# A change to a kernel

A Trainium2 kernel in raw Bass. Each change is traced through the code before it is run; then its result is given, and at the end why.

## The inputs

From the reference program:

~~~python
D_MODEL = 2048
BATCH = 1
SEQ = 256
DEPTH = 1
N_BRANCH = 4
BRANCH_W = 1024
POOL_W = BRANCH_W
POOL_WINDOWS = (2, 4, 8, 16)
POOL_GROUPS = len(POOL_WINDOWS)
POOL_GW = POOL_W // POOL_GROUPS
SGU_W = BRANCH_W
SGU_HEADS = 8
SGU_HD = SGU_W // SGU_HEADS
CHUNK = 128
N_Q_HEADS = 16
N_KV_HEADS = 2
Q_PER_KV = N_Q_HEADS // N_KV_HEADS
HEAD_DIM = 64
ATTN_W = N_Q_HEADS * HEAD_DIM
KV_W = N_KV_HEADS * HEAD_DIM
WINDOW = 128
BLOCK = 128
NUM_BUCKETS = 32
MAX_DISTANCE = 128
CONV_W = BRANCH_W
CONV_K = 31
ALPHA = (2 * DEPTH) ** 0.25
BETA = (8 * DEPTH) ** -0.25
LN_EPS = 1e-5
IN_SPLITS = (POOL_W, POOL_W,
             SGU_W, SGU_W, SGU_W,
             ATTN_W, KV_W, KV_W, ATTN_W,
             2 * CONV_W, CONV_W,
             N_BRANCH * D_MODEL)
D_IN = sum(IN_SPLITS)
SPLIT_POINTS = [int(p) for p in np.cumsum(IN_SPLITS)[:-1]]
MEM_LEN = 256
EPS = 1e-6
NEG = -1e30
BIG = 1e30
NSA_HEADS = 8
NSA_KV_HEADS = 2
NSA_GROUP = NSA_HEADS // NSA_KV_HEADS
NSA_DK = 128
def setup_inputs(seed=0):
    out = dict(first_inputs(seed))
    for name, value in second_inputs(seed + 1).items():
        if name != "x":
            out[name + "_2"] = value
    return out
def setup_inputs(seed=0):
    import zlib
    import numpy as np
    out = dict(_drawn_inputs(seed))
    spreads = {}
    factors = {'pool_scale': 5.426,
     'sgu_ln_g': 8.0,
     'sgu_ln_b': 8.0,
     'sgu_b': 4.556,
     'attn_sinks': 8.0,
     'rel_bias': 4.983,
     'conv_b': 8.0,
     'conv_ln_g': 6.306,
     'conv_ln_b': 6.868,
     'g_q_2': 3.012,
     'g_kc_2': 7.906,
     'g_ks_2': 5.666,
     'g_kw_2': 5.455,
     'b_gk_2': 3.682,
     'g_gla_out_2': 3.175,
     'g_cross_2': 8.0,
     'g_mem_2': 8.0,
     'g_cq_2': 8.0,
     'g_ck_2': 8.0,
     'g_ffn_2': 8.0}
    for name, (base, spread) in spreads.items():
        noise = np.random.default_rng([zlib.crc32(name.encode()), seed]).standard_normal(out[name].shape)
        drawn = base * np.exp(spread * noise) if base else spread * noise
        out[name] = jnp.asarray(drawn.astype(out[name].dtype))
    for name, factor in factors.items():
        out[name] = (out[name] * factor).astype(out[name].dtype)
    return out
~~~

## The kernel

This version passes the check below. Parts that the changes do not touch are left out, as marked.

~~~python
import math
from contextlib import ExitStack
import concourse.bass as bass
import numpy as np
from concourse import mybir
F32 = mybir.dt.float32
F32R = mybir.dt.float32r
BF16 = mybir.dt.bfloat16
ALU = mybir.AluOpType
ACT = mybir.ActivationFunctionType
AX = mybir.AxisListType.X
P = 128
# ... lines 13 to 19 left out
RMS_EPS = 1e-6
# ... lines 21 to 26 left out
    at, out = 0, {}
# ... lines 28 to 49 left out
AT = dict(
# ... lines 51 to 92 left out
        48402, 48414, 48501, 48502, 48502, 48514, 48714, 48902, 48914, 49200, 49201, 49600, 49601, 49602, 49614,
        49614, 49700, 50014, 50100, 50214, 50314, 50314, 50400, 50501, 50502, 50614, 50714],
# ... lines 95 to 115 stand in the diff
        self.value = {x: i + 1 for i, x in enumerate(names)}
    def up(self, name):
        self.n += 1
        assert self.value[name] == self.n, (name, self.n)
        return self.sem, 1
    def at(self, name):
        return self.sem, self.value[name]
# ... lines 123 to 125 left out
    def up(self):
        self.n += 1
        return self.sem, 1
# ... lines 129 to 133 left out
    def wait_ge(self, sem, value):
        if self.passed.get(sem.name, 0) < value:
            self.passed[sem.name] = value
            self.engine.wait_ge(sem, value)
class Ring:
    def __init__(self, tile, lo, n):
        self.tile, self.lo, self.n, self.next = tile, lo, n, 0
    def take(self, n):
        if self.next + n > self.n:
            self.next = 0
        a = self.lo + self.next
        self.next += n
        return self.tile[:, a:a + n]
# ... lines 147 to 159 left out
    def __init__(self, name, w, n, kts, op, kind, dst=None, after=(), rows=False, k0=0, flip=False, index=0):
        self.name, self.w, self.n, self.kts, self.op, self.kind = name, w, n, kts, op, kind
        self.dst, self.after, self.rows, self.k0, self.flip, self.index = dst, after, rows, k0, flip, index
# ... lines 163 to 171 left out
def body(nc, dr, out, ctx):
    def sem(name):
        return ctx.enter_context(nc.semaphore(name))
# ... lines 175 to 190 left out
    def at(reg, shape, dt=F32, off=0):
        count[0] += 1
        return nc.alloc_sbuf_tensor_at(f"t{count[0]}_{reg}", [P] + list(shape), dt, offset=where[reg] + int(off))
# ... lines 194 to 198 left out
    def par(name, a=0, b=None):
        lo, hi = PP[name]
        return pp[:, lo + a:(hi if b is None else lo + b)]
# ... lines 202 to 204 left out
    ident = con("ident")
    banks = [ctx.enter_context(nc.psum_tensor(f"ps{i}", [P, 512], F32)) for i in range(8)]
    st = at("st", [128])
    keepers = at("st", [8], off=512)
# ... lines 209 to 212 left out
    cqr = at("st", [8], off=576)
# ... lines 214 to 236 left out
    py = at("H0", [NT, 1024])
# ... lines 238 to 241 left out
    X = at("H0", [NT, D])
# ... lines 243 to 273 left out
    LP3 = at("Y1a", [16, P])
    o_nsa = at("Y0a", [NT, 1024])
    vc = at("Y0b", [2, P])
    Lc = at("R0", [240], off=7168)
    cqs = at("M0", [NT, 512])
    LX = at("Y0a", [8, 512])
    csq = at("H2", [8, P])
    cqT = at("M0", [NT, 512], off=4096)
    co = at("H3", [NT, 512])
    def attends_of(i):
        for t in range(NT):
# ... lines 285 to 290 left out
        made, o = {}, 0
# ... lines 292 to 304 left out
    def signals(thread, pe="", act="", dve=""):
        made = {}
        for engine, names in (("pe", pe), ("act", act), ("dve", dve)):
            names = names.split() if isinstance(names, str) else names
            if names:
                made[engine] = Marks(sem(f"s_{thread}_{engine}"), names)
        return made
# ... lines 312 to 315 left out
    dve_step = Steps(sem("s_dve_step"))
# ... lines 317 to 348 left out
    pre_s = signals("pre", "", [f"{x}{h}" for h in range(4) for x in ("p", "w0.", "w1.", "w2.")],
                    [f"{x}{h}" for h in range(4) for x in ("d", "p", "d0.", "w0.", "d1.", "w1.", "d2.", "w2.")])
    gn_s = signals("gn", "", each(4, "root"), each(4, "var", "x"))
    nsa_s = [signals(f"nsa{i}", each(6, "scores", "turned", "product"), each(6, "exp", "copy"),
                     each(6, "biased", "max", "out")) for i in range(2)]
# ... lines 354 to 361 stand in the diff
    z_s = signals("z", turned(*range(0, 44, 2)), turned(*range(0, 44, 2)), turned(*range(0, 44, 2)))
    fn_s = signals("fn", "", each(4, "sq") + ["root"], "var r half")
    x_s = signals("x", "", each(8, "x"), each(8, "x"))
# ... lines 365 to 376 left out
    cop = operand("Y0a", 16, lambda k: cop_s, two)
    coop = operand("H4", 4, lambda k: coop_s, two)
# ... lines 379 to 382 left out
    def unit(*args, **more):
        units.append(Unit(*args, **more))
# ... lines 385 to 388 left out
    def in1(name, kind, dst=None, after=(), index=0):
# ... lines 390 to 424 left out
    def in2(name, n, kind, dst=None):
# ... lines 426 to 436 left out
    unit("ck1", dr["w_ck1"], 256, 32, cmp_s["dve"].at("kp_k"), "hid", rows=True)
    in2("rl0", 512, "silu2", lambda t: rl[:, t, 0:512])
    unit("cv1", dr["w_cv1"], 256, 32, cmp_s["dve"].at("kp_v"), "hid", after=[cmp_s["dve"].at("kcn")], rows=True)
    in2("rl1", 512, "silu2", lambda t: rl[:, t, 512:1024])
# ... lines 441 to 447 stand in the diff
        unit(f"fg{n}", dr["w_gu"][n], 512, 16, fop, "fgate", index=n)
        unit(f"fu{n}", dr["w_gu"][11 + n], 512, 16, fop, "up", index=n)
    for n in range(4):
        unit(f"fd{n}", dr["w_down"][n], 512, 44, Z, "final", index=n)
    chunks, of, wide = [], {}, 0
# ... lines 453 to 458 left out
    def between(small, big):
        a = next(i for i, x in enumerate(chunks) if x[0].name == small)
        few, many = chunks[a:a + 8], chunks[a + 8:a + 16]
        assert many[0][0].name == many[-1][0].name == big
        mixed = many[0:1]
        for i in range(0, 8, 2):
            mixed += few[i:i + 2] + many[i + 1:i + 3]
# ... lines 466 to 471 stand in the diff
    ended = {chunks[d][0].name: d for d in range(len(chunks)) if is_last(d)}
    split_of = [d for d in range(len(chunks)) if not chunks[d][0].rows]
    split_no = {d: k for k, d in enumerate(split_of)}
    splits_after, at_d = {}, NH
    for d in range(len(chunks)):
# ... lines 477 to 480 left out
    mm = Marks(sem("s_mm"), [x for d, (u, c) in enumerate(chunks)
# ... lines 482 to 484 left out
    OUT_ACT = dict(keep=1, silu=1, sigma=1, gate=1, mem=1, keep2=1, silu2=1, cq=1, fgate=1)
# ... lines 486 to 494 left out
    kept = Marks(sem("s_kept"), outs_of(OUT_ACT, 1))
# ... lines 496 to 500 left out
        return joined.at((name, t)) if u.kind in OUT_DVE else kept.at((name, t))
# ... lines 502 to 521 left out
    te, se, ve = nc.tensor, nc.scalar, nc.vector
    def sync_program():
        sp = Engine(nc.sync)
        def load(name, dst, src):
            nc.sync.dma_start(dst, src).then_inc(landed[name], 16)
# ... lines 527 to 540 left out
        def others():
# ... lines 542 to 551 left out
            sp.wait_ge(*conv_s["dve"].at("rows"))
# ... lines 553 to 556 left out
            sp.wait_ge(*sgu_s["dve"].at("rows"))
# ... lines 558 to 620 left out
    def tensor_program():
        pe = Engine(te)
        free = {}
        def take(b):
            if b in free:
                pe.wait_ge(*free[b])
            return banks[b]
        def turns(sig, kts, pool, src, after, reader="dve"):
            for j, kt in enumerate(kts):
                b = pool[j % len(pool)]
                ps = take(b)
                for x in after:
                    pe.wait_ge(*x)
                for k in range(2):
                    for t in range(NT):
                        o = k * 256 + t * P
                        made = te.transpose(ps[:, o:o + P], src(t, kt + k), ident)
                made.then_inc(*sig["pe"].up(f"t{kt}"))
                free[b] = sig[reader].at(f"t{kt}")
                yield
                yield
        def tiles_of(buf, col=0):
            return lambda t, k: buf[:, t, col + k * P:col + (k + 1) * P]
        def attend(sig, j, bank, nh, nk, scores, L, PT, values, after, reader="dve", copier="act"):
# ... lines 645 to 664 left out
            pe.wait_ge(*sig[copier].at(f"copy{j}"))
# ... lines 666 to 817 left out
        def small_out(which, i):
            ps = take(7)
            pe.wait_ge(*kept.at((f"c{which}1", 0)))
# ... lines 821 to 837 left out
        def compress():
            for i in range(2):
                ps = take(7)
                pe.wait_ge(*kept.at(("2kcvc", 1)))
# ... lines 842 to 902 left out
        def gla():
            ps = take(4)
            pe.wait_ge(*kept.at(("2ga", 0)))
# ... lines 906 to 938 left out
            for h in range(4):
# ... lines 940 to 971 left out
                pe.wait_ge(*kept.at((f"2vl{h // 2}", 1)))
                cols = slice(h * 256, (h + 1) * 256)
                te.matmul(ps[:, 0:256], ats[:, 0:P], vl[:, 0, cols], start=True, stop=True)
                te.matmul(ps[:, 256:512], ats[:, P:256], vl[:, 0, cols], start=True, stop=False)
                te.matmul(ps[:, 256:512], ats[:, 256:384], vl[:, 1, cols], start=False, stop=True).then_inc(
# ... lines 977 to 1003 left out
        def nsa_part(i):
            base, bank = 4 * i, (6, 5)[i]
            for part, buf in enumerate((ksvs, kwvw)):
# ... lines 1007 to 1009 left out
                for j, (t, g0, nh) in enumerate(((0, base, 4), (1, base, 2), (1, base + 2, 2))):
                    nk = P * (t + 1)
                    yield from attend(
# ... lines 1013 to 1015 left out
                        lambda h, k: buf[:, k, 256 + (g0 + h) // 4 * P:384 + (g0 + h) // 4 * P],
                        [nq_s["act"].at("ks")] + [kw_s["act"].at("kw")] * part)
        def cross_in():
            for n in range(4):
                yield from turns(cop_s, (4 * n, 4 * n + 2), (4, 5), tiles_of(X), [joined.at((f"wp{n}", 1))])
# ... lines 1021 to 1049 stand in the diff
            for n in range(11):
                yield from turns(z_s, (4 * n, 4 * n + 2), (4,), tiles_of(G, -512 * n), [joined.at((f"fu{n}", 1))])
        def ffn_norm():
            for n in range(5):
                yield
        background = Background("pe", dict(
            bias_table=bias_table(), attention_start=attention_start(), attention_part0=attention_part(0),
# ... lines 1057 to 1065 stand in the diff
            if b in filled and filled[b][0] != u.name:
                pe.wait_ge(*emptied(*filled[b]))
            filled[b] = u.name, t
            return banks[b]
# ... lines 1070 to 1132 left out
    def scalar_program():
        act = Engine(se)
        def rounded(sig, kts, op, bank_of, scale=1.0, scales=None, after=lambda kt: []):
            for j, kt in enumerate(kts):
                yield
                src = banks[bank_of(j)][:].rearrange("p (k n) -> p k n", k=2)
                act.wait_ge(*sig["pe"].at(f"t{kt}"))
                for x in after(kt):
                    act.wait_ge(*x)
                if scales is None:
                    made = se.activation(op.hi[:, kt:kt + 2, :], src, ACT.Copy, scale=scale)
                else:
                    se.activation(op.hi[:, kt, :], src[:, 0, :], ACT.Copy, scale=scales(kt))
                    made = se.activation(op.hi[:, kt + 1, :], src[:, 1, :], ACT.Copy, scale=scales(kt + 1))
                made.then_inc(*sig["act"].up(f"t{kt}"))
                yield
        def copied(sig, kts, dst, bank_of, scale=1.0, after=()):
            for j, kt in enumerate(kts):
# ... lines 1151 to 1155 left out
                se.activation(dst(kt), src, ACT.Copy, scale=scale).then_inc(*sig["act"].up(f"t{kt}"))
# ... lines 1157 to 1159 left out
        def root(sig, before, name, r):
            act.wait_ge(*sig["dve"].at(before))
            se.activation(r, r, ACT.Sqrt).then_inc(*sig["act"].up(name))
        def attend(sig, j, bank, nh, nk, L, PT, ring, sinks=False, rows=None):
# ... lines 1164 to 1167 left out
            nm, sm = ring.take(nh), ring.take(nh)
# ... lines 1169 to 1178 left out
            if rows is None:
                act.wait_ge(*sig["pe"].at(f"turned{j}"))
                se.activation(PT[:, 0:nh * nk], banks[bank][:, 0:nh * nk], ACT.Copy).then_inc(
# ... lines 1182 to 1206 left out
        def conv():
            yield from copied(conv_s, (0, 2, 4, 6), in_place(glu), lambda j: 6 + j % 2)
            for q in range(2):
# ... lines 1210 to 1212 left out
                for i in (2 * q, 2 * q + 1):
                    yield
                    act.wait_ge(*conv_s["pe"].at(f"acc{i}"))
                    se.activation(glu[:, :, 256 * i:256 * i + 256],
                                  banks[6 + i % 2][:].rearrange("p (t n) -> p t n", t=2), ACT.Copy).then_inc(
# ... lines 1218 to 1227 left out
            for t in range(NT):
                act.wait_ge(*conv_s["dve"].at("rows"))
# ... lines 1230 to 1251 left out
        def pool():
            yield
            for i in range(4):
# ... lines 1255 to 1257 left out
                se.activation(mixT[:, 2 * i:2 * i + 2, :].rearrange("p a n -> p (a n)"), banks[4 + i][:],
                              ACT.Copy).then_inc(*pool_s["act"].up(f"mix{i}"))
# ... lines 1260 to 1269 left out
        def mem_stats():
            act.wait_ge(*ended_mm("b03"))
            for k in range(0, 16, 2):
                act.wait_ge(landed["memT"], 16)
                se.activation(memop.hi[:, k, :], memT32[:, k, :], ACT.Copy, scale=par("g_mem", k, k + 1))
                se.activation(memop.hi[:, k + 1, :], memT32[:, k + 1, :], ACT.Copy,
                              scale=par("g_mem", k + 1, k + 2)).then_inc(*mem_s["act"].up(f"t{k}"))
# ... lines 1277 to 1299 left out
        def norm_root(sig, name, ring, n, rows=P):
# ... lines 1301 to 1312 left out
        def keys(sig, name, buf, gain):
            yield
            act.wait_ge(*sig["pe"].at(name))
            se.activation(buf[:, :, 0:256], banks[6][:].rearrange("p (k n) -> p k n", k=2), ACT.Copy,
                          scale=par(gain)).then_inc(*sig["act"].up(name))
            yield
        def small_out(which):
            yield
            act.wait_ge(*cmp_s["pe"].at("fold" + which))
            se.activation(hT[:].rearrange("p a n -> p (a n)"), banks[7][:, 0:60], ACT.Tanh, scale=0.5).then_inc(
# ... lines 1323 to 1326 left out
        def compress():
            for i in range(2):
                yield
                act.wait_ge(*cmp_s["pe"].at(f"kt{2 * i}"))
                se.activation(kcvc[:, :, 256 * i:256 * i + 256], banks[7][:].rearrange("p (k n) -> p k n", k=2),
                              ACT.Copy).then_inc(*cmp_s["act"].up(f"kt{2 * i}"))
# ... lines 1333 to 1354 left out
            for g in range(4):
# ... lines 1356 to 1359 left out
                se.activation(LP[0:15, g, :], banks[6 + g % 2][0:15, :], ACT.Copy).then_inc(
# ... lines 1361 to 1369 left out
        def gla():
# ... lines 1371 to 1397 left out
            for h in range(4):
# ... lines 1399 to 1402 left out
                se.activation(ats[:], banks[4][:, 0:384], ACT.Copy).then_inc(*gla_s["act"].up(f"ats{h}"))
# ... lines 1404 to 1410 left out
                se.activation(vl[:, :, h * 256:(h + 1) * 256], banks[4][:].rearrange("p (t n) -> p t n", t=2),
                              ACT.Copy).then_inc(*gla_s["act"].up(f"o{h}"))
# ... lines 1413 to 1418 left out
            for i in range(2):
                yield
                act.wait_ge(*gla_s["pe"].at(f"c{2 * i}"))
                se.activation(ckv[0][:, :, 256 * i:256 * i + 256], banks[5 - i][:].rearrange("p (k n) -> p k n", k=2),
                              ACT.Copy, scale=par("g_ck")).then_inc(*gla_s["act"].up(f"c{2 * i}"))
# ... lines 1424 to 1453 left out
        def cross_in():
            yield from rounded(cop_s, range(0, 16, 2), cop, lambda j: 4 + j % 2, scales=lambda k: par("g_cross", k, k + 1),
                               after=lambda kt: [oop_s[1]["pe"].at("t14")])
        def cross_norm():
            for n in range(4):
                yield
# ... lines 1460 to 1482 stand in the diff
            for h in range(2):
                made = se.activation(co[:, t, (g0 + h) * P:(g0 + h + 1) * P], banks[4 + i][:, h * P:(h + 1) * P],
# ... lines 1485 to 1493 stand in the diff
                                   after=lambda kt: [ended_mm("wp3")])
            for n in range(11):
                yield from rounded(z_s, (4 * n, 4 * n + 2), Z, lambda j: 4)
        def ffn_norm():
            for n in range(4):
                act.wait_ge(*joined.at((f"wc{n}", 1)))
                for t in range(NT):
                    made = se.activation(G[:, t, :], X[:, t, n * 512:(n + 1) * 512], ACT.Square,
                                         accum_out=xst[:, t, n:n + 1, 0])
                made.then_inc(*fn_s["act"].up(f"sq{n}"))
                yield
            root(fn_s, "var", "root", keepers[:, 6:8])
            yield
        c1, c2, c3, cm, cl, cg_ring, ck, ca, cb, cn = rings()
        background = Background("act", dict(
            bias_table=bias_table(), attention_start=attention_start(), attention_part0=attention_part(0),
# ... lines 1510 to 1518 stand in the diff
                return
# ... lines 1520 to 1522 left out
            if d == 0:
                for j in range(2):
                    p = slice(512 * j, 512 * j + 512)
                    act.wait_ge(first_landed[j], 16)
                    se.activation(whi[:, 0, p], raw[:, 0, p], ACT.Copy).then_inc(*hi.up((0, j)))
                return
            act.wait_ge(*landed_raw(d))
            se.activation(whi[:, k % NH, 0:n], raw[:, d % NR, 0:n], ACT.Copy).then_inc(*hi.up((d, 1)))
        def split_x(g):
            act.wait_ge(landed[f"x{g}"], 16)
            se.activation(xop.hi[:, 2 * g:2 * g + 2, :], X32[:, 2 * g:2 * g + 2, :], ACT.Copy).then_inc(
                *x_s["act"].up(f"x{g}"))
        def evacuate(u, t):
# ... lines 1536 to 1559 left out
            elif u.kind == "hid":
                made = se.activation(hid[:], ps[:, 0:256], ACT.Copy)
            elif u.kind == "ga":
                act.wait_ge(*ln_s["dve"].at("half"))
# ... lines 1564 to 1570 stand in the diff
                    act.wait_ge(*z_s["pe"].at(f"t{4 * u.index - 2}"))
                made = se.activation(G[:, t, :], ps[:], ACT.Tanh, scale=half[:, t:t + 1])
            made.then_inc(*kept.up((name, t)))
# ... lines 1574 to 1592 left out
    def vector_program():
        dve = Engine(ve)
        def rest(sig, kts, op, bank_of, scale=1.0, scales=None):
            for j, kt in enumerate(kts):
                yield
                src = banks[bank_of(j)][:].rearrange("p (k n) -> p k n", k=2)
                dve.wait_ge(*sig["act"].at(f"t{kt}"))
                if scales is None:
                    made = ve.scalar_tensor_tensor(out=op.lo[:, kt:kt + 2, :], in0=src, scalar=scale,
                                                   in1=op.hi[:, kt:kt + 2, :].bitcast(F32), op0=ALU.mult,
                                                   op1=ALU.subtract)
                else:
                    for k in range(2):
                        made = ve.scalar_tensor_tensor(out=op.lo[:, kt + k, :], in0=src[:, k, :], scalar=scales(kt + k),
                                                       in1=op.hi[:, kt + k, :].bitcast(F32), op0=ALU.mult,
                                                       op1=ALU.subtract)
                made.then_inc(*sig["dve"].up(f"t{kt}"))
                yield
# ... lines 1611 to 1613 left out
        def attend(sig, j, bank, nh, nk, bias, L, ring, sinks=None, factor=None, after=()):
# ... lines 1615 to 1617 left out
            mx, nm, sm = ring.take(nh), ring.take(nh), ring.take(nh)
# ... lines 1619 to 1623 left out
            ve.tensor_reduce(mx, L3, AX, ALU.max).then_inc(*dve_step.up())
            dve.wait_ge(*dve_step.last())
            if sinks is not None:
                ex = ring.take(nh)
                ve.tensor_tensor(mx, mx, sinks, ALU.max).then_inc(*dve_step.up())
                dve.wait_ge(*dve_step.last())
                ve.tensor_tensor(ex, sinks, mx, ALU.subtract)
            ve.tensor_scalar(nm, mx, -1.0, None, ALU.mult).then_inc(*sig["dve"].up(f"max{j}"))
# ... lines 1632 to 1636 left out
            ve.reciprocal(sm, sm).then_inc(*dve_step.up())
# ... lines 1638 to 1647 left out
        def bias_table():
# ... lines 1649 to 1652 left out
            ve.tensor_copy(gt[0:16, :], banks[6][0:16, 0:384]).then_inc(*bias_s["dve"].up("table"))
            yield
        def attention_start():
            for r in range(2):
                ve.memset(kT[64 - 64 * r:128 - 64 * r, r, :, :], 0.0)
            dve.wait_ge(*kept.at(("kv", 1)))
# ... lines 1659 to 1686 left out
        def layer_norm_rows(sig, x, ring, rows_in):
# ... lines 1688 to 1698 left out
            ve.tensor_scalar(r, r, LN_EPS, None, ALU.add).then_inc(*sig["dve"].up("var"))
            dve.wait_ge(*sig["act"].at("root"))
            ve.reciprocal(r, r).then_inc(*dve_step.up())
            yield
            for i in range(2):
                cols = slice(i * 512, (i + 1) * 512)
# ... lines 1705 to 1717 left out
                else:
                    made.then_inc(*sig["dve"].up("rows"))
# ... lines 1720 to 1758 left out
        def sgu():
            dve.wait_ge(*kept.at(("v1", 1)))
# ... lines 1761 to 1765 left out
            for t in range(NT):
                for g in range(2):
                    yield
                    dve.wait_ge(*sgu_s["pe"].at(f"mix{2 * t + g}"))
                    dve.wait_ge(*kept.at(("u1", 1)))
# ... lines 1771 to 1782 left out
        def pool():
            ve.tensor_scalar(par("pool_scale"), par("pool_scale"), 0.5, None, ALU.mult).then_inc(
# ... lines 1785 to 1803 left out
        def root(sig, eps, var, back, done, r):
            ve.tensor_scalar(r, r, eps, None, ALU.add).then_inc(*sig["dve"].up(var))
            dve.wait_ge(*sig["act"].at(back))
            made = ve.reciprocal(r, r)
            made.then_inc(*(sig["dve"].up(done) if done else dve_step.up()))
# ... lines 1809 to 1845 left out
        def ln_one():
# ... lines 1847 to 1853 left out
            for n in range(4):
                cols = slice(n * 512, (n + 1) * 512)
# ... lines 1856 to 1880 left out
        def norm(sig, name, done, x, scratch, ring):
            rows, lead, width = x.shape[0], list(x.shape[1:-1]), x.shape[-1]
# ... lines 1883 to 1891 left out
            ve.tensor_scalar(r, r, 1.0 / width, RMS_EPS, ALU.mult, ALU.add).then_inc(*sig["dve"].up(f"var{name}"))
            yield
            dve.wait_ge(*sig["act"].at(f"root{name}"))
            ve.reciprocal(r, r).then_inc(*dve_step.up())
            dve.wait_ge(*dve_step.last())
            ve.tensor_tensor(x, x, r3.unsqueeze(len(lead) + 1).to_broadcast([rows] + lead + [width]), ALU.mult).then_inc(
                *sig["dve"].up(done))
        def nsa_prep():
            ve.tensor_scalar(par("g_q"), par("g_q"), P ** -0.5, None, ALU.mult)
            yield
            for t in range(NT):
                dve.wait_ge(*kept.at(("2q1", t)))
# ... lines 1904 to 1907 left out
            dve.wait_ge(*kept.at(("2ksvs", 1)))
# ... lines 1909 to 1934 left out
        def compress():
# ... lines 1936 to 1950 left out
            mx, sm = ck.take(16), ck.take(16)
            sm3 = sm.rearrange("p (t h) -> p t h", t=2)
            dve.wait_ge(*cmp_s["pe"].at("scores"))
            ve.tensor_tensor(Lc[:], banks[7][:, 0:240], con("cmp"), ALU.add).then_inc(*cmp_s["dve"].up("scores"))
            dve.wait_ge(*cmp_s["dve"].at("scores"))
            ve.tensor_reduce(mx, L3, AX, ALU.max).then_inc(*dve_step.up())
            dve.wait_ge(*dve_step.last())
            ve.tensor_tensor(L3, L3, mx.unsqueeze(2).to_broadcast([P, 16, 15]), ALU.subtract).then_inc(
# ... lines 1959 to 1961 left out
            ve.tensor_reduce(sm, L3, AX, ALU.add).then_inc(*dve_step.up())
            dve.wait_ge(*dve_step.last())
            ve.reciprocal(sm, sm).then_inc(*dve_step.up())
# ... lines 1965 to 1977 left out
            for g in (0, 2, 1, 3):
# ... lines 1979 to 1983 left out
                ve.tensor_tensor(o, o, banks[6 + g // 2][:], ALU.add).then_inc(*cmp_s["dve"].up(f"sum{g}"))
# ... lines 1985 to 1992 left out
        def gla():
# ... lines 1994 to 1996 left out
            ve.tensor_tensor(g, g, par("b_gate").unsqueeze(1).to_broadcast([P, NT, 24]), ALU.add).then_inc(
# ... lines 1998 to 2001 left out
            ve.tensor_scalar(par("g_gla"), par("g_gla"), 0.5, None, ALU.mult).then_inc(*gla_s["dve"].up("gates"))
# ... lines 2003 to 2038 left out
            for i in range(2):
                cols = slice(i * 512, (i + 1) * 512)
# ... lines 2041 to 2051 left out
            ve.tensor_scalar(par("g_cq"), par("g_cq"), P ** -0.5, None, ALU.mult).then_inc(*gla_s["dve"].up("ck"))
# ... lines 2053 to 2111 left out
        def nsa_part(i):
            base, bank, ring = 4 * i, (6, 5)[i], (ca, cb)[i]
            for part in range(2):
                if part and i == 0:
                    dve.wait_ge(*kept.at(("2kwvw", 1)))
# ... lines 2117 to 2142 left out
        def cross_in():
            yield from rest(cop_s, range(0, 16, 2), cop, lambda j: 4 + j % 2, scales=lambda k: par("g_cross", k, k + 1))
        def cross_norm():
            for n in range(4):
                dve.wait_ge(*joined.at((f"wp{n}", 1)))
                x_stats(n)
                yield
            mv = x_mean_var(ck)
            r = keepers[:, 4:6]
# ... lines 2152 to 2172 stand in the diff
            ring, sig, bank = (cg_ring, ck, ca, cb)[i], cross_s[i], banks[4 + i]
            yield
            mx, nm, sm = ring.take(2), ring.take(2), ring.take(2)
# ... lines 2176 to 2183 stand in the diff
            ve.reciprocal(sm, sm).then_inc(*sig["dve"].up("sum"))
            yield
            dve.wait_ge(*sig["pe"].at("turned"))
            ve.tensor_copy(LX[:, 2 * i + 1, :], bank[:]).then_inc(*sig["dve"].up("copy"))
# ... lines 2188 to 2196 stand in the diff
            for n in range(11):
                yield from rest(z_s, (4 * n, 4 * n + 2), Z, lambda j: 4)
        def ffn_norm():
            yield from idle(4)
            r = keepers[:, 6:8]
            dve.wait_ge(*fn_s["act"].at("sq3"))
            ve.tensor_reduce(r, xst[:, :, :, 0], AX, ALU.add).then_inc(*dve_step.up())
            dve.wait_ge(*dve_step.last())
            ve.tensor_scalar(r, r, 1.0 / D, None, ALU.mult).then_inc(*dve_step.up())
            dve.wait_ge(*dve_step.last())
            root(fn_s, RMS_EPS, "var", "root", "r", r)
            dve.wait_ge(*fn_s["dve"].at("r"))
            ve.tensor_scalar(half[:, 0:2], r, 0.5, None, ALU.mult).then_inc(*dve_step.up())
            dve.wait_ge(*dve_step.last())
            ve.tensor_tensor(half[:, 2:4], r, half[:, 0:2], ALU.mult).then_inc(*fn_s["dve"].up("half"))
            yield
        c1, c2, c3, cm, cl, cg_ring, ck, ca, cb, cn = rings()
        background = Background("dve", dict(
            bias_table=bias_table(), attention_start=attention_start(), attention_part0=attention_part(0),
# ... lines 2216 to 2224 stand in the diff
                return
            n, k = u.per * u.n, split_no[d]
            for j, p in enumerate((slice(0, 512), slice(512, 1024)) if d == 0 else (slice(0, n),)):
# ... lines 2228 to 2237 left out
        def evacuate(u, t):
# ... lines 2239 to 2241 left out
            if u.kind in ("silu", "silu2"):
                d = u.dst(t)
                dve.wait_ge(*kept.at((name, t)))
                made = ve.scalar_tensor_tensor(out=d, in0=d, scalar=1.0, in1=ps[:], op0=ALU.add, op1=ALU.mult)
            elif u.kind == "glu":
                d = u.dst(t)
                dve.wait_ge(*ended_mm(name, t))
                dve.wait_ge(*kept.at(("dg" + name[2], t)))
                made = ve.scalar_tensor_tensor(out=d, in0=d, scalar=1.0, in1=ps[:], op0=ALU.add, op1=ALU.mult)
            elif u.kind in ("first", "more"):
# ... lines 2252 to 2254 left out
                dve.wait_ge(*kept.at(("g" + name[1:], t)))
# ... lines 2256 to 2269 left out
            elif u.kind == "fgate":
                dve.wait_ge(*kept.at((name, t)))
# ... lines 2272 to 2308 left out
    up = np.ones((P, 256))
# ... lines 2310 to 2344 left out
def kernel(**inputs):
# ... lines 2346 to 2349 left out
    arrays, dr = {}, {}
# ... lines 2351 to 2354 left out
    def pack(name, blocks, per):
        flat, spans, off = [], [], 0
        for b in blocks:
            K, n = b.shape
            flat.append(b.reshape(K // P // per, per, P, n).transpose(0, 2, 1, 3).reshape(-1))
            spans.append((off, K // P // per, n))
            off += K * n
        ap = give(name, np.concatenate(flat))
        return [ap[o:o + c * P * per * n].rearrange("(c p k n) -> c p k n", p=P, k=per, n=n) for o, c, n in spans]
    def cols(w, width=512):
        return [w[:, a:a + width] for a in range(0, w.shape[1], width)]
# ... lines 2366 to 2377 left out
    dr["w_in2"] = dict(zip(S2, pack("w_in2", [w[:, a:b] for a, b in S2.values()], 2)))
    dr["w_in2"]["ga"] = pack("w_ga", [np.concatenate([w[:, 4632:4648], w[:, 2560:2584]], 1)], 16)[0]
    dr["w_ck1"] = pack("w_ck1", [x["w_ck1_2"][0]], 4)[0]
# ... lines 2381 to 2387 stand in the diff
    dr["w_gu"] = pack("w_gu", cols(x["w_gu_2"][0]), 2)
    dr["w_down"] = pack("w_down", cols(x["w_down_2"][0]), 2)
    def chan(v):
        return v.reshape(-1, P).T
    def rows(v, n=P):
# ... lines 2393 to 2426 left out
~~~

## The check

Each version is built for the chip and then run in the instruction-level simulator with its race detector on. The run must end, and the outputs must be finite and agree with the reference within bounds. A version can fail by a data race, a semaphore race, a deadlock, NaN or inf, wrong values, a read of memory that it has not written, or a refusal by the build. The simulator fills memory that was never written with NaN and refuses most reads of bytes that still belong to an earlier tile. The race detector takes semaphore waits and drains, with what follows from them, as order. Queue order serves between TensorE's matmuls and transposes, except in the row-tile case below; on another engine it does not order a compute instruction's write after an earlier compute instruction's read, whatever the distance. It also counts as data races, when nothing orders them, two engines on one PSUM bank and 32-partition quadrant, reads included; two matmuls from different row tiles of one tiling mode into one bank and quadrant; and two Pool instructions in which different Q7 cores both read or both write the same 16 partitions, the cores being counted from each operand's start partition. A wait on an engine's compute instruction covers its earlier compute instructions. Most reads of SBUF or PSUM bytes last written under another tensor's name are refused, padding included.

## Change 1, to the kernel above

~~~diff
--- before.py
+++ after.py
@@ -95,21 +95,24 @@
     nsa_part1=[47302, 47314, 47514, 47600, 47601, 47602, 47701, 47702, 48014, 48100, 48102, 48114, 48114, 48214,
         48501, 48502, 48514, 48614, 49200, 49201, 49600, 49601, 49602, 49614, 49614, 49700, 50014, 50100, 50214,
         50314, 50314, 50400, 50502, 50514, 50614, 50714],
-    cross_in=[52902, 52914, 52914, 53000, 53302, 53314, 53314, 53400, 53702, 53714, 53714, 53800, 54214, 54300, 54300,
-        54301],
+    cross_in=[52902, 52914, 52914, 53000, 53302, 53314, 53314, 53400, 53702, 53714, 53714, 53800, 54202, 54206, 54206,
+        54214],
     cross_norm=[52814, 53214, 53614, 54014, 54014],
-    cross_q=[54814, 54814, 54820, 54820],
-    cross_rms=[54814, 54820],
-    cross0=[54826, 54827, 54830, 54831, 54834, 54835],
-    cross1=[54826, 54827, 54831, 54832, 54834, 54835],
-    cross2=[54823, 54824, 54828, 54829, 54833, 54834],
-    cross3=[54826, 54827, 54833, 54834, 54835, 54836],
-    cross_out=[54836, 54837, 54900, 54901],
-    ffn_in=[55102, 55114, 55202, 55214, 55314, 55400, 55501, 55502, 55614, 55700, 55802, 55814, 55914, 56000, 56101,
+    cross_q0=[54414, 54500, 54502, 54504],
+    cross_rms0=[54414, 54500, 54504, 54506],
+    cross0=[54506, 54601, 54704, 54706, 54801, 54803],
+    cross1=[54600, 54603, 54714, 54802, 54804, 54806],
+    cross_out0=[54814, 54820],
+    cross_q1=[54814, 54820, 54821, 54822],
+    cross_rms1=[54814, 54820, 54821, 54822],
+    cross2=[54821, 54823, 54914, 55000, 55002, 55014],
+    cross3=[54823, 54824, 55001, 55002, 55014, 55020],
+    cross_out1=[55021, 55022],
+    ffn_in=[55202, 55214, 55302, 55314, 55400, 55402, 55501, 55502, 55614, 55700, 55802, 55814, 55914, 56000, 56101,
         56102, 57302, 57314, 57402, 57414, 58902, 58914, 59002, 59014, 60502, 60514, 60602, 60614, 62102, 62114,
         62202, 62214, 63702, 63714, 63802, 63814, 65302, 65314, 65402, 65414, 66902, 66914, 67002, 67014, 68502,
         68514, 68602, 68614, 70102, 70114, 70202, 70214, 71702, 71714, 71802, 71814, 73302, 73314, 73402, 73414],
-    ffn_norm=[55100, 55300, 55501, 55700, 55700])
+    ffn_norm=[55200, 55300, 55501, 55700, 55700])
 class Marks:
     def __init__(self, sem, names):
         self.sem, self.n = sem, 0
@@ -354,8 +357,8 @@
     kw_s = signals("kw", "kw", "root kw", "var kw")
     cop_s = signals("cop", turned(*range(0, 16, 2)), turned(*range(0, 16, 2)), turned(*range(0, 16, 2)))
     cn_s = signals("cn", "", "root", "var r")
-    cq_s = signals("cq", "t0 t1", "t0 t1")
-    cr_s = signals("cr", "", "root", "var r")
+    cq_s = [signals(f"cq{i}", "t0 t1", "t0 t1") for i in range(2)]
+    cr_s = [signals(f"cr{i}", "", "root", "var r") for i in range(2)]
     cross_s = [signals(f"cross{i}", "scores turned product", "exp out", "max sum copy") for i in range(4)]
     coop_s = signals("coop", turned(0, 2), turned(0, 2), turned(0, 2))
     fop_s = signals("fop", turned(*range(0, 16, 2)), turned(*range(0, 16, 2)), turned(*range(0, 16, 2)))
@@ -441,7 +444,8 @@
     for i in range(2):
         for n in range(4):
             unit(f"w{'lp'[i]}{n}", dr["w_out2"][n][4 * i:4 * i + 4], 512, 8, oop, "add", k0=8 * i, index=n)
-    unit("cq", dr["w_cq"], 512, 16, cop, "cq", lambda t: cqs[:, t, :])
+    for i in range(2):
+        unit(f"cq{i}", dr["w_cq"][i], 256, 16, cop, "cq", lambda t, i=i: cqs[:, t, 256 * i:256 * i + 256])
     for n in range(4):
         unit(f"wc{n}", dr["w_co"][n], 512, 4, coop, "add", index=n)
     for n in range(11):
@@ -466,6 +470,11 @@
         chunks[a:a + 16] = mixed
     between("ck1", "2rl0")
     between("cv1", "2rl1")
+    def crossed(one, other):
+        a = next(i for i, x in enumerate(chunks) if x[0].name == one)
+        assert chunks[a + 3][0].name == other and chunks[a + 1][0].name == one
+        chunks[a + 1], chunks[a + 2] = chunks[a + 2], chunks[a + 1]
+    crossed("wc0", "wc1")
     def is_last(d):
         u, c = chunks[d]
         return (c + 1) * u.per == u.kts
@@ -1021,29 +1030,30 @@
         def cross_norm():
             for n in range(5):
                 yield
-        def cross_q():
+        def cross_q(i):
             for t in range(NT):
-                ps = take(4 + t)
-                pe.wait_ge(*kept.at(("cq", t)))
-                for h in range(4):
-                    made = te.transpose(ps[:, h * P:(h + 1) * P], cqs[:, t, h * P:(h + 1) * P], ident)
-                made.then_inc(*cq_s["pe"].up(f"t{t}"))
-                free[4 + t] = cq_s["act"].at(f"t{t}")
-                yield
-                yield
-        def cross_rms():
-            yield
-            yield
+                b = 4 + 2 * i + t
+                ps = take(b)
+                pe.wait_ge(*kept.at((f"cq{i}", t)))
+                for k in range(2):
+                    h = 2 * i + k
+                    made = te.transpose(ps[:, k * P:(k + 1) * P], cqs[:, t, h * P:(h + 1) * P], ident)
+                made.then_inc(*cq_s[i]["pe"].up(f"t{t}"))
+                free[b] = cq_s[i]["act"].at(f"t{t}")
+                yield
+                yield
+        def cross_rms(i):
+            for j in range(4):
+                yield
         def cross(i):
             t, g0 = i % 2, 2 * (i // 2)
             yield from attend(
                 cross_s[i], "", 4 + i, 2, 256, lambda h: (pair(cqT, g0 + h)[:, t * P:(t + 1) * P], pair(ckv[0], g0 + h)),
                 LX[:, 2 * i, :], LX[:, 2 * i + 1, :], lambda h, k: ckv[1][:, k, (g0 + h) * P:(g0 + h + 1) * P],
-                [cq_s["act"].at(f"t{t}")], reader="act", copier="dve")
-        def cross_out():
-            for i in range(2):
-                yield from turns(coop_s, (2 * i,), (4 + 2 * i,), tiles_of(co),
-                                 [cross_s[2 * i]["act"].at("out"), cross_s[2 * i + 1]["act"].at("out")])
+                [cq_s[i // 2]["act"].at(f"t{t}")], reader="act", copier="dve")
+        def cross_out(i):
+            yield from turns(coop_s, (2 * i,), (4 + 2 * i,), tiles_of(co),
+                             [cross_s[2 * i]["act"].at("out"), cross_s[2 * i + 1]["act"].at("out")])
         def ffn_in():
             for n in range(4):
                 yield from turns(fop_s, (4 * n, 4 * n + 2), (4,), tiles_of(X), [joined.at((f"wc{n}", 1))])
@@ -1057,9 +1067,9 @@
             attention_part1=attention_part(1), attention_end=attention_end(), conv=conv(), sgu=sgu(), pool=pool(),
             finish_one=finish_one(), mem_stats=mem_stats(), ln_one=ln_one(), nsa_prep=nsa_prep(), compress=compress(),
             gla=gla(), gla_ahead=gla_ahead(), gla_norms=gla_norms(), nsa_part0=nsa_part(0), nsa_part1=nsa_part(1),
-            cross_in=cross_in(), cross_norm=cross_norm(), cross_q=cross_q(), cross_rms=cross_rms(), cross0=cross(0),
-            cross1=cross(1), cross2=cross(2), cross3=cross(3), cross_out=cross_out(), ffn_in=ffn_in(),
-            ffn_norm=ffn_norm()))
+            cross_in=cross_in(), cross_norm=cross_norm(), cross_q0=cross_q(0), cross_rms0=cross_rms(0), cross0=cross(0),
+            cross1=cross(1), cross_out0=cross_out(0), cross_q1=cross_q(1), cross_rms1=cross_rms(1), cross2=cross(2),
+            cross3=cross(3), cross_out1=cross_out(1), ffn_in=ffn_in(), ffn_norm=ffn_norm()))
         filled = {}
         def product_bank(u, t):
             b = 2 * u.slot + t
@@ -1460,23 +1470,25 @@
             ck.take(4)
             root(cn_s, "var", "root", keepers[:, 4:6])
             yield
-        def cross_q():
-            to = cqT[:].rearrange("p a (b n) -> p b a n", b=2)
+        def cross_q(i):
             for t in range(NT):
                 yield
-                act.wait_ge(*cq_s["pe"].at(f"t{t}"))
+                act.wait_ge(*cq_s[i]["pe"].at(f"t{t}"))
                 act.wait_ge(*gla_s["dve"].at("ck"))
-                se.activation(to[:, :, :, t * P:(t + 1) * P], banks[4 + t][:].rearrange("p (b a n) -> p b a n", b=2, a=2),
-                              ACT.Copy, scale=par("g_cq")).then_inc(*cq_s["act"].up(f"t{t}"))
-                yield
-        def cross_rms():
-            yield
-            root(cr_s, "var", "root", cqr[:])
+                o = i * 256 + t * P
+                se.activation(cqT[:, :, o:o + P], banks[4 + 2 * i + t][:, 0:256].rearrange("p (b n) -> p b n", b=2),
+                              ACT.Copy, scale=par("g_cq")).then_inc(*cq_s[i]["act"].up(f"t{t}"))
+                yield
+        def cross_rms(i):
+            yield
+            yield
+            root(cr_s[i], "var", "root", cqr[:, 4 * i:4 * i + 4])
+            yield
             yield
         def cross(i):
             t, g0 = i % 2, 2 * (i // 2)
             ring = (cg_ring, ck, ca, cb)[i]
-            rows = cqr[:, 4 * t + g0:4 * t + g0 + 2]
+            rows = cqr[:, 2 * i:2 * i + 2]
             sm = yield from attend(cross_s[i], "", 4 + i, 2, 256, LX[:, 2 * i, :], LX[:, 2 * i + 1, :], ring, rows=rows)
             act.wait_ge(*cross_s[i]["pe"].at("product"))
             act.wait_ge(*cross_s[i]["dve"].at("sum"))
@@ -1485,9 +1497,8 @@
                                      ACT.Copy, scale=sm[:, h:h + 1])
             made.then_inc(*cross_s[i]["act"].up("out"))
             yield
-        def cross_out():
-            for i in range(2):
-                yield from rounded(coop_s, (2 * i,), coop, lambda j: 4 + 2 * i)
+        def cross_out(i):
+            yield from rounded(coop_s, (2 * i,), coop, lambda j: 4 + 2 * i)
         def ffn_in():
             for n in range(4):
                 yield from rounded(fop_s, (4 * n, 4 * n + 2), fop, lambda j: 4, scales=lambda k: par("g_ffn", k, k + 1),
@@ -1510,9 +1521,9 @@
             attention_part1=attention_part(1), attention_end=attention_end(), conv=conv(), sgu=sgu(), pool=pool(),
             finish_one=finish_one(), mem_stats=mem_stats(), ln_one=ln_one(), nsa_prep=nsa_prep(), compress=compress(),
             gla=gla(), gla_ahead=gla_ahead(), gla_norms=gla_norms(), nsa_part0=nsa_part(0), nsa_part1=nsa_part(1),
-            cross_in=cross_in(), cross_norm=cross_norm(), cross_q=cross_q(), cross_rms=cross_rms(), cross0=cross(0),
-            cross1=cross(1), cross2=cross(2), cross3=cross(3), cross_out=cross_out(), ffn_in=ffn_in(),
-            ffn_norm=ffn_norm()))
+            cross_in=cross_in(), cross_norm=cross_norm(), cross_q0=cross_q(0), cross_rms0=cross_rms(0), cross0=cross(0),
+            cross1=cross(1), cross_out0=cross_out(0), cross_q1=cross_q(1), cross_rms1=cross_rms(1), cross2=cross(2),
+            cross3=cross(3), cross_out1=cross_out(1), ffn_in=ffn_in(), ffn_norm=ffn_norm()))
         def split(d):
             u, c = chunks[d]
             if u.rows:
@@ -1564,7 +1575,7 @@
                 made = se.activation(aT[0:40, :], ps[0:40, 0:256], ACT.Copy)
             elif u.kind == "cq":
                 act.wait_ge(*cn_s["dve"].at("r"))
-                made = se.activation(u.dst(t), ps[:], ACT.Copy, scale=keepers[:, 4 + t:5 + t])
+                made = se.activation(u.dst(t), ps[:, 0:u.n], ACT.Copy, scale=keepers[:, 4 + t:5 + t])
             elif u.kind == "fgate":
                 act.wait_ge(*fn_s["dve"].at("half"))
                 if u.index:
@@ -2152,21 +2163,25 @@
             mean_square(mv, r)
             root(cn_s, RMS_EPS, "var", "root", "r", r)
             yield
-        def cross_q():
+        def cross_q(i):
             yield from idle(4)
-        def cross_rms():
-            r = cqr[:]
+        def cross_rms(i):
+            r = cqr[:, 4 * i:4 * i + 4]
             for t in range(NT):
-                x3 = cqs[:, t, :].rearrange("p (h d) -> p h d", d=P)
-                dve.wait_ge(*kept.at(("cq", t)))
-                ve.tensor_tensor(csq[:, 4 * t:4 * t + 4, :], x3, x3, ALU.mult).then_inc(*dve_step.up())
+                x3 = cqs[:, t, 256 * i:256 * i + 256].rearrange("p (h d) -> p h d", d=P)
+                dve.wait_ge(*kept.at((f"cq{i}", t)))
+                q = csq[:, 4 * t + 2 * i:4 * t + 2 * i + 2, :]
+                ve.tensor_tensor(q, x3, x3, ALU.mult).then_inc(*dve_step.up())
                 dve.wait_ge(*dve_step.last())
-                ve.tensor_reduce(r[:, 4 * t:4 * t + 4], csq[:, 4 * t:4 * t + 4, :], AX, ALU.add).then_inc(*dve_step.up())
+                ve.tensor_reduce(r[:, 2 * t:2 * t + 2], q, AX, ALU.add).then_inc(*dve_step.up())
+                if t == 0:
+                    yield
             dve.wait_ge(*dve_step.last())
-            ve.tensor_scalar(r, r, 1.0 / P, RMS_EPS, ALU.mult, ALU.add).then_inc(*cr_s["dve"].up("var"))
-            yield
-            dve.wait_ge(*cr_s["act"].at("root"))
-            ve.reciprocal(r, r).then_inc(*cr_s["dve"].up("r"))
+            ve.tensor_scalar(r, r, 1.0 / P, RMS_EPS, ALU.mult, ALU.add).then_inc(*cr_s[i]["dve"].up("var"))
+            yield
+            yield
+            dve.wait_ge(*cr_s[i]["act"].at("root"))
+            ve.reciprocal(r, r).then_inc(*cr_s[i]["dve"].up("r"))
             yield
         def cross(i):
             t, g0 = i % 2, 2 * (i // 2)
@@ -2176,8 +2191,8 @@
             dve.wait_ge(*sig["pe"].at("scores"))
             ve.tensor_reduce(mx, bank[:, 0:512].rearrange("p (h k) -> p h k", h=2), AX, ALU.max).then_inc(*dve_step.up())
             dve.wait_ge(*dve_step.last())
-            dve.wait_ge(*cr_s["dve"].at("r"))
-            ve.scalar_tensor_tensor(out=nm, in0=mx, scalar=-1.0, in1=cqr[:, 4 * t + g0:4 * t + g0 + 2], op0=ALU.mult,
+            dve.wait_ge(*cr_s[i // 2]["dve"].at("r"))
+            ve.scalar_tensor_tensor(out=nm, in0=mx, scalar=-1.0, in1=cqr[:, 2 * i:2 * i + 2], op0=ALU.mult,
                                     op1=ALU.mult).then_inc(*sig["dve"].up("max"))
             yield
             dve.wait_ge(*sig["act"].at("exp"))
@@ -2188,9 +2203,8 @@
             yield
             yield
             yield
-        def cross_out():
-            for i in range(2):
-                yield from rest(coop_s, (2 * i,), coop, lambda j: 4 + 2 * i)
+        def cross_out(i):
+            yield from rest(coop_s, (2 * i,), coop, lambda j: 4 + 2 * i)
         def ffn_in():
             for n in range(4):
                 yield from rest(fop_s, (4 * n, 4 * n + 2), fop, lambda j: 4, scales=lambda k: par("g_ffn", k, k + 1))
@@ -2216,9 +2230,9 @@
             attention_part1=attention_part(1), attention_end=attention_end(), conv=conv(), sgu=sgu(), pool=pool(),
             finish_one=finish_one(), mem_stats=mem_stats(), ln_one=ln_one(), nsa_prep=nsa_prep(), compress=compress(),
             gla=gla(), gla_ahead=gla_ahead(), gla_norms=gla_norms(), nsa_part0=nsa_part(0), nsa_part1=nsa_part(1),
-            cross_in=cross_in(), cross_norm=cross_norm(), cross_q=cross_q(), cross_rms=cross_rms(), cross0=cross(0),
-            cross1=cross(1), cross2=cross(2), cross3=cross(3), cross_out=cross_out(), ffn_in=ffn_in(),
-            ffn_norm=ffn_norm()))
+            cross_in=cross_in(), cross_norm=cross_norm(), cross_q0=cross_q(0), cross_rms0=cross_rms(0), cross0=cross(0),
+            cross1=cross(1), cross_out0=cross_out(0), cross_q1=cross_q(1), cross_rms1=cross_rms(1), cross2=cross(2),
+            cross3=cross(3), cross_out1=cross_out(1), ffn_in=ffn_in(), ffn_norm=ffn_norm()))
         def split(d):
             u, c = chunks[d]
             if u.rows:
@@ -2381,7 +2395,7 @@
     dr["w_cv1"] = pack("w_cv1", [x["w_cv1_2"][0]], 4)[0]
     w = x["w_out_2"][0]
     dr["w_out2"] = pack("w_out2", cols(np.concatenate([w[BRANCH:], w[:BRANCH]])), 2)
-    dr["w_cq"] = pack("w_cq", [x["w_cq_2"][0]], 2)[0]
+    dr["w_cq"] = pack("w_cq", cols(x["w_cq_2"][0], 256), 4)
     dr["w_ck"] = pack("w_ck", [x["w_ck_2"][0]], 2)[0]
     dr["w_cv"] = pack("w_cv", [x["w_cv_2"][0]], 2)[0]
     dr["w_co"] = pack("w_co", cols(x["w_co_2"][0]), 2)
~~~

### Trace

1. Hunks in order.
- Schedule lists: earlier entries for the end of `cross_in`; `cross_q`, `cross_rms` and `cross_out` split into halves 0 and 1; `cross0`/`cross1` moved into chunks 545 to 548.
- Signals: `cq_s` and `cr_s` become lists of two.
- Units: `cq` (n=512) becomes `cq0`, `cq1` (n=256).
- `crossed("wc0", "wc1")` swaps two chunks.
- PE: `cross_q(i)` on banks 4+2i+t, and `cross_out(i)`.
- ACT: the `cqT` copy, `cqr` slices, and `evacuate` reading `ps[:, 0:u.n]`.
- DVE: `cross_rms(i)` on slices of `csq` and `cqr`.
- The `Background` dictionaries, and `w_cq` packed in 256-column halves with per=4.

2. Chunk numbers. `cross_norm=[52814, 53214, 53614, 54014, ...]` waits on `joined.at((f"wp{n}", 1))`, so wp0 to wp3 end at chunks 528, 532, 536 and 540. Each cq half has 16 k-tiles at 4 per chunk. So cq0 is 541 to 544 and cq1 is 545 to 548, as the old 8-chunk cq was. Then wc0 and wc1 fill 549 to 552. A chunk holds 4*256 = 1024 columns, as 2*512 did. `cols(x["w_cq_2"][0], 256)` yields two blocks, and `dr["w_cq"][i]` picks one. The sizes agree.

3. Does `crossed` break the accumulations? With a=549, the order becomes wc0c0, wc1c0, wc0c1, wc1c1. The assertion on `chunks[a + 3]` sees wc1, and `ended` is built afterwards, giving wc0=551 and wc1=552. Two partial sums are open together, which needs different `u.slot`; the slot assignment is among the left-out lines. `product_bank` waits on `emptied` only when the name changes. Nothing printed fails.

4. Are `cross_in`'s last tiles ready in time? cq0's chunk 544 reads k-tiles 12 to 15. Their turns run at 54202 to 54214, after wp3 ended at 540. Earlier tiles have earlier turns: 8 to 11 at 53702 to 53800, before chunk 543. This closes.

5. Layout of `cqT`. The old view put head h=2b+a at `cqT[:, a, b*256 + t*128]`. The new code copies heads 2i+k to `cqT[:, k, i*256 + t*128]`, with o = 0, 128, 256, 384. For i=1, t=1 that is heads 2 and 3 at 384 to 511. The source is `banks[...][:, 0:256]` viewed [P,2,128], equal in shape. Same places, so this closes.

6. Indices of `cqr` and `csq`. `cross_rms(i)` writes `r[:, 2*t:2*t+2]` inside `cqr[:, 4*i:...]`, so column 4i+2t. `cross(j)` with j=2i+t reads 2j = 4i+2t. For j=0, 1, 2, 3 that is columns 0, 2, 4, 6. The `csq` rows are 0-1 and 4-5 for i=0, 2-3 and 6-7 for i=1: disjoint. The reduce for t=0 has no immediate wait, but `dve.wait_ge(*dve_step.last())` before the `tensor_scalar` waits on a later step and covers it.

7. Can the threads deadlock? ACT copies cq0's t0 at 54500 (second advance) and t1 at 54504 (fourth). PE transposes at 54414 and 54502, and cross0 starts at 54506. DVE raises `var` on its second advance, ACT takes the root on its third, and DVE the reciprocal on its fourth, at 54506; cross0's maximum follows at 54601. For the second half, t0 is copied at 54820 before cross2 at 54821, and t1 at 54822 before cross3 at 54823. `cross_out0` at 54814 follows the cross0/cross1 entries 54803 and 54806. No cycle is visible.

8. PSUM banks. cross_q0 uses 4 and 5, which cross0 and cross1 reuse; cross_q1 uses 6 and 7, which cross2 and cross3 reuse. Each `take(b)` waits on the reader stored in `free[b]`, now `cq_s[i]["act"].at(f"t{t}")`. cross_out0 takes bank 4 after cross0's `out`. No unordered access appears here.

9. What other bytes do cross0 and cross1 touch, now that they run before cq1 ends? `LX = at("Y0a", [8, 512])` begins at Y0a: 8*512*4 = 16384 bytes. `cop = operand("Y0a", 16, ...)` also names Y0a. cq1 is a unit on `cop`, so PE reads all 16 k-tiles of it again in chunks 545 to 548. Formerly every cross thread began at 54823 or later, and `cross_q` itself first waited on `kept.at(("cq", t))`, after the last read of `cop`. That ordering is gone for cross0 and cross1.

10. Could timing order the overlap by chance? `operand`'s body is left out. If `hi` comes first, its tile is 256 columns of 4 bytes (it is bitcast to F32), so 1024 bytes. `LX[:, 0, :]` then covers tiles 0 and 1, `LX[:, 1, :]` tiles 2 and 3, `LX[:, 2, :]` (bytes 4096 to 6143) tiles 4 and 5, and `LX[:, 3, :]` tiles 6 and 7. Chunk 545 reads tiles 0 to 3, and chunk 546 reads 4 to 7.

cross0's exponential depends on its scores, issued at 54506 in chunk 545; tiles 0 and 1 may have been read by then. So cross0 may survive.

11. Now cross1, with `cross1=[54600, 54603, 54714, ...]`. DVE's `cross` yields first and computes the maximum on its second advance, which fits PE issuing scores on the first, label 54600, at chunk 546's opening. The chain is PE `scores`, then DVE `dve.wait_ge(*sig["pe"].at("scores"))` and `max`, then ACT's exponential into `LX[:, 2, :]`. A wait on `scores` covers PE instructions before it, but most of chunk 546's matmuls on tiles 4 and 5 come after it in the queue. Labels order each engine's own program only; 54603 on ACT does not mean PE has passed 54603.

Other waits on ACT? Splitting weights waits for reuse of `whi[:, k % NH, ...]`, which can cover only products of an older chunk. cq1's evacuation comes at 548. No printed wait orders the ACT write after chunk 546's read.

12. Correction on certainty: PE `attend` is partly left out. If its scores came on the second advance, 54603, tiles 4 and 5 might already be read. Yet the second half's labels fit the first advance: cross2 begins right after its t0 copy and cross3 right after its t1 copy. If `lo` came first with the same size, the same tiles collide; if it were narrower, later tiles would.

13. Remaining places: the evacuation slice `ps[:, 0:u.n]` is 256 wide and matches `cqs[:, t, 256*i:256*i+256]`. ACT's scale columns are [P,1]. Other tenants of M0, H2, H3 and H4 at the earlier time are not all printed.

14. Weighing. The forecast is a data race: cross1's exponential on ACT writes `LX` in Y0a while PE still reads `cop` there for cq1, with no semaphore between. Overwritten operand bytes could also show as a read under another name or as wrong values, but the unordered pair should be met first. The doubt lies in the unseen `operand` and PE `attend`.

Verdict before the run: it fails with a data race (chance of passing: 23 in 100).

### Result

The version failed with a data race.

~~~text
RaceCondition: Single-core race (core 0)
WRITE(t80_Y0a_128) without proper synchronization with prior op READ(t102_Y0a_150) which is PE instruction #7431, but this WRITE is only synchronized with PE instructions through #7419.
Prior Instruction I-10252 :  PE Matmult out=[dt.float32@ps3_set:[[512, 128], [1, 256]]] in=[dt.float32r@t3_wlo_51_set+2048:[[4096, 128], [1, 256]], dt.float32r@t102_Y0a_150_set+1152:[[4096, 128], [1, 128]]] start_tensor_calc=False stop_tensor_calc=False tile_size=(128, 128) tile_position=(0, 0) 
Current Instruction I-16404 : ACT Activation wait:S[s_cross1_dve]>=1 out=[dt.float32@t80_Y0a_128_set+1024:[[4096, 128], [1, 256]], dt.float32@t6_st_54_set+40:[[128, 128], [1, 1]]] in=[dt.float32@ps5_set:[[512, 128], [1, 256]], dt.float32@t6_st_54_set+38:[[128, 128], [1, 1]], dt.float32@t11_st_59_set+2:[[8, 128], [1, 1]], 0] func=ActivationFunctionType.Exp 
~~~

## Why change 1 failed

Another version passed the same check. Against the failing version:

~~~diff
--- before.py
+++ after.py
@@ -279,7 +279,7 @@
     vc = at("Y0b", [2, P])
     Lc = at("R0", [240], off=7168)
     cqs = at("M0", [NT, 512])
-    LX = at("Y0a", [8, 512])
+    LX = at("A", [8, 512])
     csq = at("H2", [8, P])
     cqT = at("M0", [NT, 512], off=4096)
     co = at("H3", [NT, 512])
@@ -1508,6 +1508,8 @@
         def ffn_norm():
             for n in range(4):
                 act.wait_ge(*joined.at((f"wc{n}", 1)))
+                if n:
+                    act.wait_ge(*fn_s["act"].at(f"sq{n - 1}"))
                 for t in range(NT):
                     made = se.activation(G[:, t, :], X[:, t, n * 512:(n + 1) * 512], ACT.Square,
                                          accum_out=xst[:, t, n:n + 1, 0])
~~~

The message names the pair. `LX = at("Y0a", [8, 512])` shares Y0a with `cop = operand("Y0a", 16, ...)`. The write at element 1024 = 2*512 is head 0 of `LX[:, 2, :]`, cross1's exponential, 256 elements long. The read at 1152 = 4*256+128 is k-tile 4, t=1, inside 1024 to 1279. Its 256-column output in ps3 and its place in time make it cq1's product, in chunk 546.

The change split `cq` and moved cross0 and cross1 into 545 to 548, while cq1 still reads `cop`. The exponential's wait, `s_cross1_dve` >= 1, leads through the maximum back to cross1's scores, hence PE only through #7419; the matmul is #7431. Before the change the same alias stood, but the earliest cross entry was 54823 and transposes waited on `kept.at(("cq", t))`.

The rule is the check's: a write by one engine to bytes that another engine reads needs order from semaphore waits or drains. The first hunk puts `LX` in "A", removing the alias; this is a cure for this pair. The second hunk adds an ACT wait before later writes to `G` in `ffn_norm` and does not touch this pair. A chip could be harmed too: the Trainium skill ("Trainium Architecture — The Big Picture") says engines synchronise only through semaphores, so late matmuls could read exponentials as operands (not run).

The trace in hindsight. Steps 9 to 11 decided it: the alias in Y0a, tiles 4 and 5 under `LX[:, 2, :]`, cross1 against chunk 546. The message settles step 12's doubts: cross1's scores precede the tile-4 matmul, and the float32r tile of `cop` that was hit lies so that its tile 4 meets `LX[:, 2, :]`; likely it is `hi`. Steps 10 and 12 rested on left-out `operand` and PE `attend`. Step 10's view that cross0 may survive is not settled by one reported pair. Step 13 left the other tenants open, and step 3 left `u.slot` open; the passing version, which keeps `crossed`, showed no fault there in the simulator.

To carry over. When attention threads are moved earlier to overlap a projection, list every scratch tile they write and check whether it shares a region with an operand that the projection still reads; a wait on scores covers only PE instructions before them.
